# Router logits computed token-major in one PSUM bank, with the bank and job schedule of the tail renumbered

A Trainium2 kernel in raw Bass, reviewed for correctness before it was run.

## The reference

~~~python
import math
import jax, jax.numpy as jnp
from jax import lax
import numpy as np
D_MODEL = 1024
BATCH = 1
SEQ = 256
DEPTH = 1
DA_HEADS = 4
DA_HD = 64
DA_WIDTH = DA_HEADS * 2 * DA_HD
ML_HEADS = 4
ML_HD = 128
ML_WIDTH = ML_HEADS * ML_HD
CONV_W = 4
CHUNK = 64
Q_BLOCK = 128
N_GROUPS = 4
EXPERTS_PER_GROUP = 8
TOP_K = 2
D_EXPERT = 256
EPS = 1e-6
IN_SIZES = (DA_WIDTH, DA_WIDTH, DA_WIDTH,
            2 * ML_WIDTH, ML_WIDTH, ML_WIDTH,
            2 * ML_HEADS,
            D_MODEL, D_MODEL)
N_IN = sum(IN_SIZES)
kernel_name = 'hybrid_diffattn_mlstm_hmoe_adaln'
def rmsnorm(x, g):
    x32 = x.astype(jnp.float32)
    y = x32 * lax.rsqrt(jnp.mean(x32 * x32, axis=-1, keepdims=True) + EPS)
    return y.astype(x.dtype) * g
def alibi_slopes(n):
    return jnp.asarray(2.0 ** (-8.0 * np.arange(1, n + 1) / n), dtype=jnp.float32)
def causal_conv(x, w, b):
    K = w.shape[0]
    S = x.shape[1]
    xp = jnp.pad(x, ((0, 0), (K - 1, 0), (0, 0)))
    return sum(xp[:, j:j + S] * w[j] for j in range(K)) + b
def diff_attention(q, k, v, lam, lambda_init, head_gain):
    B, S = q.shape[:2]
    nb = S // Q_BLOCK
    slopes = alibi_slopes(DA_HEADS)
    scale = DA_HD ** -0.5
    qb = q.reshape(B, nb, Q_BLOCK, DA_HEADS, 2, DA_HD).swapaxes(0, 1)
    kpos = jnp.arange(S)
    def block(args):
        qi, bi = args
        s = jnp.einsum('bqhcd,bkhcd->bhcqk', qi, k).astype(jnp.float32) * scale
        qpos = bi * Q_BLOCK + jnp.arange(Q_BLOCK)
        dist = (qpos[:, None] - kpos[None, :]).astype(jnp.float32)
        s = s - (slopes[:, None, None] * dist)[None, :, None]
        s = jnp.where(dist >= 0, s, -jnp.inf)
        p = jax.nn.softmax(s, axis=-1)
        a = p[:, :, 0] - lam * p[:, :, 1]
        return jnp.einsum('bhqk,bkhe->bqhe', a.astype(v.dtype), v)
    o = lax.map(block, (qb, jnp.arange(nb)))
    o = o.swapaxes(0, 1).reshape(B, S, DA_HEADS, 2 * DA_HD)
    o = rmsnorm(o, head_gain) * (1.0 - lambda_init)
    return o.reshape(B, S, DA_WIDTH)
def mlstm(q, k, v, i_pre, f_pre):
    B, S, H, dh = q.shape
    nc = S // CHUNK
    f32 = jnp.float32
    k = k * dh ** -0.5
    logi = i_pre.astype(f32)
    logf = jax.nn.log_sigmoid(f_pre.astype(f32))
    def to_chunks(t):
        return t.reshape(B, nc, CHUNK, *t.shape[2:]).swapaxes(0, 1)
    xs = (to_chunks(q), to_chunks(k), to_chunks(v), to_chunks(logi), to_chunks(logf))
    causal = jnp.tril(jnp.ones((CHUNK, CHUNK), dtype=bool))
    def step(carry, inp):
        C, n, m = carry
        qc, kc, vc, li, lf = inp
        qc = qc.astype(f32); kc = kc.astype(f32); vc = vc.astype(f32)
        bh = jnp.cumsum(lf, axis=1).swapaxes(1, 2)
        ih = li.swapaxes(1, 2)
        g = bh[..., -1]
        Dm = bh[..., :, None] - bh[..., None, :] + ih[..., None, :]
        Dm = jnp.where(causal, Dm, -jnp.inf)
        inter = bh + m[..., None]
        mj = jnp.maximum(inter, Dm.max(-1))
        w_intra = jnp.exp(Dm - mj[..., None])
        w_inter = jnp.exp(inter - mj)
        qk = jnp.einsum('bjhd,bshd->bhjs', qc, kc) * w_intra
        num = (jnp.einsum('bhjs,bshe->bjhe', qk, vc)
               + jnp.einsum('bhed,bjhd->bjhe', C, qc) * w_inter.swapaxes(1, 2)[..., None])
        den = qk.sum(-1) + w_inter * jnp.einsum('bhd,bjhd->bhj', n, qc)
        denom = jnp.maximum(jnp.abs(den), jnp.exp(-mj)).swapaxes(1, 2)
        h = num / denom[..., None]
        a = g[..., None] - bh + ih
        m_new = jnp.maximum(g + m, a.max(-1))
        wa = jnp.exp(a - m_new[..., None])
        decay = jnp.exp(g + m - m_new)
        C_new = decay[..., None, None] * C + jnp.einsum('bhs,bshe,bshd->bhed', wa, vc, kc)
        n_new = decay[..., None] * n + jnp.einsum('bhs,bshd->bhd', wa, kc)
        return (C_new, n_new, m_new), h
    init = (jnp.zeros((B, H, dh, dh), f32), jnp.zeros((B, H, dh), f32), jnp.zeros((B, H), f32))
    _, hs = lax.scan(step, init, xs)
    return hs.swapaxes(0, 1).reshape(B, S, H, dh).astype(q.dtype)
def hier_moe(h, w_rg, b_rg, w_re, b_re, w_e1, w_e3, w_e2):
    B, S, D = h.shape
    f32 = jnp.float32
    t = h.reshape(-1, D)
    T = t.shape[0]
    g_logits = (t @ w_rg + b_rg).astype(f32)
    g_prob = jax.nn.softmax(g_logits, axis=-1)
    g_sel = jnp.argmax(g_logits, axis=-1)
    p_grp = jnp.take_along_axis(g_prob, g_sel[:, None], axis=1)[:, 0]
    e_logits = (t @ w_re + b_re).astype(f32).reshape(T, N_GROUPS, EXPERTS_PER_GROUP)
    e_sel = jnp.take_along_axis(e_logits, g_sel[:, None, None], axis=1)[:, 0]
    e_prob = jax.nn.softmax(e_sel, axis=-1)
    topv, topi = lax.top_k(e_prob, TOP_K)
    topv = topv / topv.sum(-1, keepdims=True)
    w_e = jnp.einsum('tke,tk->te', jax.nn.one_hot(topi, EXPERTS_PER_GROUP, dtype=f32), topv)
    gate = (jax.nn.one_hot(g_sel, N_GROUPS, dtype=f32)[:, :, None]
            * w_e[:, None, :] * p_grp[:, None, None]).astype(t.dtype)
    y = jnp.zeros_like(t)
    for gi in range(N_GROUPS):
        a = jnp.einsum('td,edf->tef', t, w_e1[gi])
        b = jnp.einsum('td,edf->tef', t, w_e3[gi])
        hid = jax.nn.silu(a) * b * gate[:, gi, :, None]
        y = y + jnp.einsum('tef,efd->td', hid, w_e2[gi])
    return y.reshape(B, S, D)
def setup_inputs(seed: int = 0) -> dict:
    key = jax.random.key(seed)
    ks = jax.random.split(key, 32)
    L, D, G, E, F = DEPTH, D_MODEL, N_GROUPS, EXPERTS_PER_GROUP, D_EXPERT
    nrm = lambda k, shape, s: jax.random.normal(k, shape, jnp.float32) * s
    f_bias = jnp.broadcast_to(jnp.linspace(3.0, 6.0, ML_HEADS, dtype=jnp.float32), (L, ML_HEADS))
    b_if = jnp.concatenate([nrm(ks[5], (L, ML_HEADS), 0.1),
                            f_bias + nrm(ks[6], (L, ML_HEADS), 0.1)], axis=-1)
    return {
        'x': nrm(ks[0], (BATCH, SEQ, D), 1.0),
        'c': nrm(ks[1], (BATCH, D), 1.0),
        'w_ada': nrm(ks[2], (L, D, 6 * D), 0.5 * D ** -0.5),
        'b_ada': nrm(ks[3], (L, 6 * D), 0.01),
        'norm1': 1.0 + nrm(ks[4], (L, D), 0.02),
        'w_in': nrm(ks[7], (L, D, N_IN), D ** -0.5),
        'b_if': b_if,
        'conv_w': nrm(ks[8], (L, CONV_W, 2 * ML_WIDTH), CONV_W ** -0.5),
        'conv_b': nrm(ks[9], (L, 2 * ML_WIDTH), 0.01),
        'lam_q1': nrm(ks[10], (L, DA_HD), 0.1),
        'lam_k1': nrm(ks[11], (L, DA_HD), 0.1),
        'lam_q2': nrm(ks[12], (L, DA_HD), 0.1),
        'lam_k2': nrm(ks[13], (L, DA_HD), 0.1),
        'diff_norm': 1.0 + nrm(ks[14], (L, 2 * DA_HD), 0.02),
        'mlstm_norm': 1.0 + nrm(ks[15], (L, ML_HD), 0.02),
        'w_br_a': nrm(ks[16], (L, DA_WIDTH, D), DA_WIDTH ** -0.5),
        'w_br_m': nrm(ks[17], (L, ML_WIDTH, D), ML_WIDTH ** -0.5),
        'w_out': nrm(ks[18], (L, D, D), D ** -0.5),
        'norm2': 1.0 + nrm(ks[19], (L, D), 0.02),
        'w_rg': nrm(ks[20], (L, D, G), D ** -0.5),
        'b_rg': nrm(ks[21], (L, G), 0.01),
        'w_re': nrm(ks[22], (L, D, G * E), D ** -0.5),
        'b_re': nrm(ks[23], (L, G * E), 0.01),
        'w_e1': nrm(ks[24], (L, G, E, D, F), D ** -0.5),
        'w_e3': nrm(ks[25], (L, G, E, D, F), D ** -0.5),
        'w_e2': nrm(ks[26], (L, G, E, F, D), F ** -0.5),
        'norm_f': 1.0 + nrm(ks[27], (D,), 0.02),
    }
def reference(x, c, w_ada, b_ada, norm1, w_in, b_if, conv_w, conv_b, lam_q1, lam_k1, lam_q2, lam_k2,
              diff_norm, mlstm_norm, w_br_a, w_br_m, w_out, norm2, w_rg, b_rg, w_re, b_re,
              w_e1, w_e3, w_e2, norm_f):
    B, S, D = x.shape
    cs = jax.nn.silu(c)
    split_idx = list(np.cumsum(IN_SIZES)[:-1])
    for l in range(DEPTH):
        mod = (cs @ w_ada[l] + b_ada[l])[:, None, :]
        sh1, sc1, gt1, sh2, sc2, gt2 = jnp.split(mod, 6, axis=-1)
        h = rmsnorm(x, norm1[l]) * (1.0 + sc1) + sh1
        proj = h @ w_in[l]
        da_q, da_k, da_v, ml_qk, ml_v, ml_o, ml_if, g_a, g_m = jnp.split(proj, split_idx, axis=-1)
        lambda_init = 0.8 - 0.6 * math.exp(-0.3 * l)
        lam = (jnp.exp(jnp.sum(lam_q1[l] * lam_k1[l])) - jnp.exp(jnp.sum(lam_q2[l] * lam_k2[l]))
               + lambda_init)
        y_a = diff_attention(da_q.reshape(B, S, DA_HEADS, 2, DA_HD),
                             da_k.reshape(B, S, DA_HEADS, 2, DA_HD),
                             da_v.reshape(B, S, DA_HEADS, 2 * DA_HD),
                             lam, lambda_init, diff_norm[l])
        qk = jax.nn.silu(causal_conv(ml_qk, conv_w[l], conv_b[l]))
        m_q, m_k = jnp.split(qk, 2, axis=-1)
        gates = ml_if + b_if[l]
        h_t = mlstm(m_q.reshape(B, S, ML_HEADS, ML_HD), m_k.reshape(B, S, ML_HEADS, ML_HD),
                    ml_v.reshape(B, S, ML_HEADS, ML_HD), gates[..., :ML_HEADS], gates[..., ML_HEADS:])
        o_gate = jax.nn.sigmoid(ml_o).reshape(B, S, ML_HEADS, ML_HD)
        y_m = rmsnorm(o_gate * h_t, mlstm_norm[l]).reshape(B, S, ML_WIDTH)
        merged = jax.nn.sigmoid(g_a) * (y_a @ w_br_a[l]) + jax.nn.sigmoid(g_m) * (y_m @ w_br_m[l])
        x = x + gt1 * (merged @ w_out[l])
        h2 = rmsnorm(x, norm2[l]) * (1.0 + sc2) + sh2
        x = x + gt2 * hier_moe(h2, w_rg[l], b_rg[l], w_re[l], b_re[l], w_e1[l], w_e3[l], w_e2[l])
    return rmsnorm(x, norm_f)
_drawn_inputs = setup_inputs
def setup_inputs(seed=0):
    import zlib
    import numpy as np
    out = dict(_drawn_inputs(seed))
    spreads = {}
    factors = {'b_ada': 4.398,
     'norm1': 6.064,
     'conv_b': 64.0,
     'lam_q1': 8.0,
     'lam_q2': 4.417,
     'diff_norm': 8.0,
     'mlstm_norm': 8.0,
     'norm2': 4.487,
     'b_rg': 8.0,
     'b_re': 8.0,
     'norm_f': 9.676}
    for name, (base, spread) in spreads.items():
        noise = np.random.default_rng([zlib.crc32(name.encode()), seed]).standard_normal(out[name].shape)
        drawn = base * np.exp(spread * noise) if base else spread * noise
        out[name] = __import__('jax').numpy.asarray(drawn.astype(out[name].dtype))
    for name, factor in factors.items():
        out[name] = (out[name] * factor).astype(out[name].dtype)
    return out
~~~

## The kernel before

This version passed the check below.

Parts that the change does not touch are left out, as marked.

~~~python
from contextlib import ExitStack
import numpy as np
import concourse.bass as bass
from concourse import mybir
F32 = mybir.dt.float32
F32R = mybir.dt.float32r
I32 = mybir.dt.int32
U32 = mybir.dt.uint32
ALU = mybir.AluOpType
ACT = mybir.ActivationFunctionType
AX = mybir.AxisListType
P = 128
D, T = 1024, 256
KD, TT = D // P, T // P
HEADS, DA_HD = 4, 64
EPS = 1e-6
G, E, F = 4, 8, 256
NE = G * E
QUAD = 4
NQ = NE // QUAD
CAP = P // QUAD
PASSES = T // CAP
LAMBDA_INIT = 0.8 - 0.6 * float(np.exp(-0.3 * 0))
NEG = -1.0e30
RING = 8
HI = 3
SLOTS = RING + HI + 1
UNIT = 2048
ROWS, NROWS = {}, 0
# ... lines 30 to 33 left out
C_Q, C_K, C_V, C_MQK, C_MV, C_MO, C_IF, C_GA, C_GM = 0, 512, 1024, 1536, 2560, 3072, 3584, 3592, 4616
# ... lines 35 to 47 left out
def unit_jobs():
    jobs = ["ada0"] * 4 + ["ada1"] * 4 + [f"qk{i}" for i in range(4)] + ["ada3"] * 4 + ["v0", "v1"]
    jobs += ["ml0", "ml1"] + ["ada4"] * 4 + ["ml2", "ml3", "mv0", "mv1"] + ["ada2"] * 4 + ["mo0", "mo1"]
    jobs += [f"ga{i}" for i in range(4)] + [f"gm{i}" for i in range(4)]
    return jobs + ["bra1", "bra3", "brm1", "brm3"] + ["ada5"] * 4 + [f"wo{i}" for i in range(4)]
UNITS = unit_list()
NPRE = len(UNITS)
DENSE = [n for n, (kind, _) in enumerate(UNITS) if kind != "ada"]
QUAD_UNITS = [(w, e) for w in ("w1", "w3", "w2") for e in range(QUAD)]
UP_UNITS = 8
QU = len(QUAD_UNITS)
XSLOTS = SLOTS + 4
LOOP = 4
assert LOOP * QU % XSLOTS == 0 and NQ % LOOP == 0
TURNS = LOOP * QU // XSLOTS
QUAD_POS = {u: i for i, u in enumerate(QUAD_UNITS)}
JOBS = (["cT", "ada0", "vT"] + [f"xT{i}" for i in range(4)] + ["adaT0", "ada1", "adaT1", "if"]
        + ["qk0", "ifT", "qk1", "qk2", "qk3"]
        + ["ada3", "v0", "adaT3", "v1"] + [f"s{i}" for i in range(8)] + ["ml0", "ml1", "ada4", "ml2", "ml3", "adaT4"]
        + ["cols", "Mb0", "Mb1", "mv0", "aT0", "aT1", "mv1", "rb", "ada2", "o0", "o1", "aT2", "mo0", "aT3", "mo1"]
        + ["ga0", "ga1", "gt1b0", "gt1b1", "ms0", "ms1", "ga2", "num0", "ms2", "num1", "ms3", "ga3", "num2", "num3"]
        + ["yaT0", "yaT1"] + [f"gm{i}" for i in range(4)] + ["ymT0", "ymT1"]
        + [f"bra{i}" for i in range(4)] + [f"brm{i}" for i in range(4)]
        + ["ada5", "wo0", "wo1", "wo2", "x2T0", "x2T1", "wo3", "x2T2", "lgT", "x2T3", "lg", "gt2b0", "gt2b1", "rank"])
UNIT_JOB = unit_jobs()
DENSE_JOB = [UNIT_JOB[n] for n in DENSE]
JOB = {n: i for i, n in enumerate(JOBS)}
CONSTS, NCONST = {}, 0
for _name, _shape in (("ident", (P,)), ("ones", (P,)), ("tri", (P,)), ("alibi", (HEADS, 384)), ("mask", (384,)),
                      ("slot", (TT, QUAD, CAP)), ("iota8", (TT, 8)), ("own", (32,))):
    CONSTS[_name] = (NCONST, _shape)
    NCONST += int(np.prod(_shape))
def constants():
    out = np.zeros((P, NCONST), np.float32)
    def put(name, value):
        c0, shape = CONSTS[name]
        out[:, c0:c0 + int(np.prod(shape))] = np.broadcast_to(value, (P,) + shape).reshape(P, -1)
    i = np.arange(P)
    put("ident", np.eye(P))
    put("ones", np.ones((P, P)))
    put("tri", (i[:, None] < i[None, :]) * 1.0)
    slopes = 2.0 ** (-8.0 * np.arange(1, HEADS + 1) / HEADS)
# ... lines 90 to 98 left out
def build(nc, t, out):
    with ExitStack() as ctx:
        def sb(name, shape, dt=F32):
            return ctx.enter_context(nc.sbuf_tensor(name, [P] + list(shape), dt))
        def sem(name):
            return ctx.enter_context(nc.semaphore(name))
        def both(name, shape):
            with nc.sbuf_tensor(name + "_r", [P] + list(shape), F32R) as rounded:
# ... lines 107 to 111 left out
        xn = sb("xn", [TT, D])
        hT, hT_lo = both("hT", [KD, T])
        qkT, yT_lo = both("qkT", [8, T])
        v = sb("v", [TT, 512])
# ... lines 116 to 121 left out
        WT = sb("WT", [2, 384])
        o = sb("o", [TT, 512])
        tmp = sb("tmp", [2, 512])
        vrows = sb("vrows", [P])
        cols = sb("cols", [NROWS])
        pcol = sb("pcol", [3, KD])
        w_if, w_if_lo = both("w_if", [KD, 8])
        w_if_hi = sb("w_if_hi", [KD, 8], F32R)
        b_r = sb("b_r", [G + NE])
        w_r = sb("w_r", [KD, G + NE])
        sm = sb("sm", [320])
        router = sb("router", [800])
        flag = sb("flag", [1], I32)
        idx = sb("idx", [2, TT, 8], U32)
        ga = gm
        gm2 = mqk
        sc = att[:, 0:1536].rearrange("p (b c n) -> p b c n", b=2, c=2)
        a_sb = xn[:].rearrange("p a n -> p (a n)")[:, 0:1536].rearrange("p (h n) -> p h n", h=HEADS)
        wts = [WT[:, 0], WT[:, 1], att[:, 1536:1920], att[:, 1920:2304]]
        aT = att[:, 2304:3072].rearrange("p (b n) -> p b n", b=2)
        gt1b = att[:, 0:1024]
        gt2b = att[:, 1024:2048]
        nfb = att[:, 2048:3072]
        lgT = tmp[:, 0, 0:T]
        yT, yT_hi = qkT, raw_r[:, :, 0:T]
        hT_hi = ring_r[:, SLOTS - 1, :].rearrange("p (k n) -> p k n", k=KD)
        merged_hi = hT_hi
        sig, act_a, hid = tmp[:, 0, 0:F], tmp[:, 0, F:2 * F], tmp[:, 1, 0:F]
        hidT = WT[:].rearrange("p b n -> p (b n)")[:, 0:2 * P].rearrange("p (f n) -> p f n", f=2)
        arow = sb("arow", [2, 256])
        rbias = sb("rbias", [G + NE])
        lamv = tmp[:, 0, 0:4 * DA_HD].rearrange("p (a n) -> p a n", a=4)
        spare = const[:, CONSTS["alibi"][0]:CONSTS["alibi"][0] + 1024]
        pone = spare[:, 0:256].rearrange("p (t e n) -> p t e n", t=TT, e=QUAD)
        pgate = spare[:, 256:512].rearrange("p (t e n) -> p t e n", t=TT, e=QUAD)
        ptg = spare[:, 512:1024].rearrange("p (b t n) -> p b t n", b=2, t=TT)
        grow = o[:].rearrange("p a (b n) -> p (a b) n", b=2)
        xg = raw[:, :, 0:256].rearrange("p k (b n) -> p b k n", b=2)
        outs = v
        outs2 = outs[:].rearrange("p a n -> p (a n)")
        junk = hT[:].rearrange("p a n -> p (a n)")
        def K(name):
            c0, shape = CONSTS[name]
# ... lines 165 to 169 left out
            return ap
        ident, ones = K("ident"), K("ones")
        def col(name, i=0, n=1):
            r0 = ROWS[name][0]
# ... lines 174 to 188 left out
            if len(shape) == 2:
                return ap.rearrange("p (a b) -> p a b", a=shape[0])
            if len(shape) == 3:
                return ap.rearrange("p (a b c) -> p a b c", a=shape[0], b=shape[1])
            return ap
        bank = [ctx.enter_context(nc.psum_tensor(f"bank{i}", [P, 512], F32)) for i in range(8)]
        bank_full = [sem(f"bank_full{i}") for i in range(8)]
        bank_free = [sem(f"bank_free{i}") for i in range(8)]
        def pb(job):
            return bank[JOB[job] % 8]
        def full(job):
            return bank_full[JOB[job] % 8], JOB[job] // 8 + 1
        def free(job):
            return bank_free[JOB[job] % 8], JOB[job] // 8 + 1
        def filled(ins, job):
            ins.then_inc(bank_full[JOB[job] % 8], 1)
        def release(ins, job):
            ins.then_inc(bank_free[JOB[job] % 8], 1)
        y_banks = [pb(job) for job in ("wo3", "x2T2", "lgT", "x2T3")]
        token_bank, up_bank, out_banks = pb("lg"), pb("gt2b0"), (pb("gt2b1"), pb("rank"))
        x_in, const_in, const2_in, c_in, vec_in, pcol_in, bc_in, nf_in, gt1_in, gt2_in, wr_in, out_done = (
            sem(n) for n in ("x_in", "const_in", "const2_in", "c_in", "vec_in", "pcol_in", "bc_in", "nf_in", "gt1_in",
                             "gt2_in", "wr_in", "out_done"))
        landed = [sem(f"landed{i}") for i in range(XSLOTS)]
        used = sem("used")
        dve_chain, act_chain = sem("dve_chain"), sem("act_chain")
        names = ["sq", "var", "std", "xn_r", "cols_r", "mod1", "gates", "gexp", "gln", "grows", "conv_out", "mqk_r",
                 "smax", "pexp", "a_r", "emn", "warg", "wexp", "pv", "h_sq", "var2", "std2", "hn_r", "var3", "std3",
                 "mod2", "mod2p", "wr_r", "merged", "lexp", "lam_e", "x2", "sq2", "var4", "std4", "x2n", "lg_r",
                 "rexp", "mask_r", "flag_r", "pads", "sq5", "var5", "std5", "y_out",
                 "g_full", "g_evac", "pg_ready", "pt_full", "pt_evac", "sig_r", "hid_done", "hT_evac",
                 "o_dve", "scat", "act_end", "dve_end", "moe_chain", "y_full", "r_chain", "w_hi", "w_lo", "h_hi",
                 "h_hi_dve", "h_lo", "if_hi", "y_lo", "m_hi", "m_lo", "r4"]
        s = {n: sem(n) for n in names}
        w_ada = t["w_ada"][0].rearrange("(k p) n -> p k n", p=P)
        w_in = t["w_in"][0].rearrange("(k p) n -> p k n", p=P)
        w_bra = t["w_br_a"][0].rearrange("(k p) n -> p k n", p=P)
# ... lines 226 to 234 left out
        def slot(i):
            return ring[:, i, :] if i < SLOTS else (hT, qkT, gm, mqk)[i - SLOTS][:].rearrange("p a n -> p (a n)")
        def unit(n, k):
            return slot(slot_of(n)).rearrange("p (k n) -> p k n", k=k)
# ... lines 239 to 242 left out
        def _(sp):
# ... lines 244 to 252 left out
                if kind == "ada":
                    i, k0 = c0
                    sp.dma_start(unit(n, 2), w_ada[:, k0:k0 + 2, i * D:(i + 1) * D]).then_inc(landed[slot_of(n)], 16)
                    continue
                k = 4 if kind in ("br_a", "br_m") else 8
                w = UNIT // k
                sp.dma_start(unit(n, k), src[kind][:, :, c0:c0 + w]).then_inc(landed[slot_of(n)], 16)
            def load(q, j, u):
                w, e = QUAD_UNITS[u]
                i = slot_of(NPRE + (j * QU + u) % XSLOTS)
                expert = w_e[w][q * QUAD + e] if isinstance(q, int) else \
                    w_e[w][bass.ds(q * QUAD + e, 1)].rearrange("a p n -> p (a n)")
                sp.dma_start(slot(i), expert).then_inc(landed[i], 16)
            def load_round(r, q0, first=0):
                for m in range(first, LOOP * QU):
                    sp.wait_ge(used, r * (LOOP * QU) + (m - XSLOTS + 1))
                    load(q0 + m // QU, m // QU, m % QU)
            last = [full(UNIT_JOB[NPRE + u - RING]) for u in range(RING)] + [full("wo3")] * (SLOTS - RING)
            last += [full("lgT"), full("brm3"), full("wo3"), (s["merged"], 4)]
            for m in range(XSLOTS):
                sp.wait_ge(*last[m])
                load(m // QU, m // QU, m % QU)
            load_round(0, 0, XSLOTS)
            with sp.Fori(1, NQ // LOOP) as r:
                load_round(r, r * LOOP)
            sp.wait_ge(s["flag_r"], 1)
            over = sp.value_load(flag[0:1, 0:1], min_val=0, max_val=1)
            with sp.If(over > 0):
                with sp.Fori(1, PASSES) as p:
                    with sp.Fori(0, NQ // LOOP) as r:
                        load_round(p * (NQ // LOOP) + r, r * LOOP)
            for tt in range(TT):
                for c in range(2):
                    sl = slice(512 * c, 512 * c + 512)
                    sp.wait_ge(s["y_out"], 2 * tt + c + 1)
                    sp.dma_start(out[0, tt * P:(tt + 1) * P, sl], x[:, tt, sl]).then_inc(out_done, 16)
            sp.wait_ge(out_done, 16 * 2 * TT)
# ... lines 290 to 298 left out
        def _(act):
# ... lines 300 to 332 left out
            act.wait_ge(s["mod1"], 2)
            for dst in (hT_hi, hT):
                for i in range(2):
                    act.wait_ge(*full(f"xT{i}"))
                    for j in range(2):
                        k = 2 * i + j
                        ins = act.activation(dst[:, k, :], pb(f"xT{i}")[:, j * T:(j + 1) * T], ACT.Identity,
                                             bias=S("B1", KD)[:, k:k + 1], scale=S("A1", KD)[:, k:k + 1])
                    if dst is hT:
                        release(ins, f"xT{i}")
                    else:
# ... lines 344 to 349 left out
            act.dma_start(b_r[:, 0:G], t["b_rg"][0].partition_broadcast(P)).then_inc(wr_in, 16)
            act.dma_start(b_r[:, G:G + NE], t["b_re"][0].partition_broadcast(P)).then_inc(wr_in, 16)
            act.dma_start(w_r[:, :, 0:G], t["w_rg"][0].rearrange("(k p) n -> p k n", p=P)).then_inc(wr_in, 16)
            act.dma_start(w_r[:, :, G:G + NE], t["w_re"][0].rearrange("(k p) n -> p k n", p=P)).then_inc(wr_in, 16)
            act.wait_ge(s["lam_e"], 1)
            act.activation(S("lexp", 2), S("ldot", 2), ACT.Exp).then_inc(s["lexp"], 1)
# ... lines 356 to 466 left out
            for i in range(4):
                act.wait_ge(s["merged"], i + 1)
                act.activation(merged_hi[:, 2 * i:2 * i + 2, :], ga[:, 2 * i:2 * i + 2, :], ACT.Copy).then_inc(s["m_hi"], 1)
            split(28)
# ... lines 471 to 541 left out
        def _(dve):
# ... lines 543 to 550 left out
            def rows(i):
                dve.wait_ge(*full(f"ada{i}"))
                if i >= 2:
                    last = {3: "adaT1", 4: "adaT0", 2: "adaT4", 5: "adaT3"}[i]
                    dve.wait_ge(*full(last))
                release(dve.tensor_copy(arow[:, i % 2, :], pb(f"ada{i}")[:, 0:256]), f"ada{i}")
            def columns(dst, i):
# ... lines 558 to 642 left out
            def scores(h):
                if h >= 2:
                    dve.wait_ge(s["a_r"], 2 * h - 2)
                for c in range(2):
# ... lines 647 to 652 left out
                    dve.tensor_reduce(S(f"nmx{h % 2}", 4)[:, 2 * c + 1:2 * c + 2], sc[:, h % 2, c, P:384], AX.X, ALU.max,
                                      negate=True).then_inc(s["smax"], 1)
            def combine(h):
                dve.wait_ge(s["pexp"], 2 * h + 2)
# ... lines 657 to 692 left out
            def own_columns(dst, i):
                mine = tmp[:, 1, 0:256].rearrange("p (q k) -> p q k", k=KD)
                link(dve.tensor_tensor(mine, arow[:, i % 2, :].rearrange("p (q k) -> p q k", k=KD),
                                       K("own").unsqueeze(2).to_broadcast([P, 32, KD]), ALU.mult))
# ... lines 697 to 722 left out
            dve.wait_ge(*full("rb"))
            release(dve.tensor_tensor(rbias[:], pb("rb")[:, 0:G + NE], b_r[:], ALU.add), "rb")
            dve.wait_ge(*free("rb"))
            for k in range(KD):
                dve.tensor_scalar(w_r[:, k, :], w_r[:, k, :], A2[:, k:k + 1], None, ALU.mult).then_inc(s["wr_r"], 1)
            dve.wait_ge(s["h_sq"], 1)
            dve.tensor_scalar(S("var2", 8), S("ms2", 8), 1.0 / P, EPS, ALU.mult, ALU.add).then_inc(s["var2"], 1)
# ... lines 730 to 793 left out
            for i in range(4):
# ... lines 795 to 798 left out
                dve.wait_ge(*free(job))
                own(dve.tensor_tensor(va, va, view, ALU.add), "merged", i + 1)
                if i:
                    merged_low(i - 1)
            merged_low(3)
            def residual(i):
# ... lines 805 to 807 left out
                g = gt1b[:, 256 * i:256 * i + 256].unsqueeze(1).to_broadcast([P, TT, 256])
                tv = tmp[:, 0, :].rearrange("p (t n) -> p t n", t=2)
                release(dve.tensor_tensor(tv, pb(f"wo{i}")[:].rearrange("p (t n) -> p t n", t=2), g, ALU.mult), f"wo{i}")
                dve.wait_ge(*free(f"wo{i}"))
                xv = x[:, :, 256 * i:256 * i + 256]
                own(dve.tensor_tensor(xv, xv, tv, ALU.add), "x2", i + 1)
            rows(5)
            for i in range(4):
                residual(i)
            dve.memset(ptg[:, 1], 0.0).then_inc(s["pt_evac"], 1)
            dve.memset(outs2, 0.0).then_inc(s["o_dve"], 1)
            dve.memset(hid, 0.0).then_inc(s["hid_done"], 1)
            dve.wait_ge(s["sq2"], 1)
            link(dve.tensor_reduce(S("ms4s", TT), S("ms4", 8).rearrange("p (i t) -> p t i", t=TT), AX.X, ALU.add))
            dve.tensor_scalar(S("var4", TT), S("ms4s", TT), 1.0 / D, EPS, ALU.mult, ALU.add).then_inc(s["var4"], 1)
            dve.wait_ge(s["std4"], 1)
            own(dve.reciprocal(S("r4", TT), S("std4", TT)), "r4", 1)
            lg, g8 = R("lg", TT, 36), R("g8", TT, 8)
            link(dve.memset(g8, -3.0e38))
            dve.wait_ge(*full("lgT"))
            release(dve.tensor_copy(lgT[0:G + NE, :], pb("lgT")[0:G + NE, 0:T]), "lgT")
            dve.wait_ge(*full("lg"))
            release(dve.tensor_tensor(lg, pb("lg")[:, 0:72].rearrange("p (t n) -> p t n", t=2),
                                      S("r4", TT).unsqueeze(2).to_broadcast([P, TT, 36]), ALU.mult), "lg")
            dve.wait_ge(*free("lg"))
            link(dve.tensor_tensor(lg, lg, rbias[:].unsqueeze(1).to_broadcast([P, TT, 36]), ALU.add))
            link(dve.tensor_copy(g8[:, :, 0:G], lg[:, :, 0:G]))
            g_top, e_top, esel = R("g_top", TT, 8), R("e_top", TT, 8), R("esel", TT, 8)
            for tt in range(TT):
                ins = dve.max(g_top[:, tt, :], g8[:, tt, :])
            link(ins)
            dve.tensor_scalar(R("ngmax", TT).unsqueeze(2), g_top[:, :, 0:1], -1.0, None, ALU.mult).then_inc(s["lg_r"], 1)
            for tt in range(TT):
                ins = dve.max_index(idx[:, 0, tt, :], g_top[:, tt, :], g8[:, tt, :])
            link(ins)
            gi, ei = R("gi", TT, 8), R("ei", TT, 8)
            link(dve.tensor_copy(gi, idx[:, 0]))
            ohg = R("ohg", TT, G)
            iota8 = K("iota8")
            link(dve.tensor_tensor(ohg, iota8[:, :, 0:G], gi[:, :, 0:1].to_broadcast([P, TT, G]), ALU.is_equal))
            prod = R("prod", TT, G, E)
            e_lg = lg[:, :, G:G + NE].rearrange("p t (g e) -> p t g e", g=G)
            link(dve.tensor_tensor(prod, e_lg, ohg.unsqueeze(3).to_broadcast([P, TT, G, E]), ALU.mult))
            link(dve.tensor_reduce(esel, prod.rearrange("p t g e -> p t e g"), AX.X, ALU.add))
# ... lines 852 to 863 left out
            link(dve.tensor_tensor(m8, oh1, oh2, ALU.add))
            mask = R("mask", TT, NE)
            own(dve.tensor_tensor(mask.rearrange("p t (g e) -> p t g e", g=G),
                                  ohg.unsqueeze(3).to_broadcast([P, TT, G, E]),
                                  m8.unsqueeze(2).to_broadcast([P, TT, G, E]), ALU.mult), "mask_r", 1)
            NX = NE + QUAD
            gate, rank = R("gate", TT, NX), R("rank", TT, NX)
            dve.wait_ge(*full("rank"))
            link(dve.scalar_tensor_tensor(out=rank[:, :, 0:NE], in0=pb("rank")[:, 0:2 * NE].rearrange("p (t n) -> p t n", t=2),
                                          scalar=1.0, in1=mask, op0=ALU.add, op1=ALU.mult))
            link(dve.tensor_scalar(rank[:, :, 0:NE], rank[:, :, 0:NE], -1.0, None, ALU.add))
            dve.tensor_tensor(pone[:], K("slot"), rank[:, :, 0:QUAD].unsqueeze(3).to_broadcast([P, TT, QUAD, CAP]),
                              ALU.is_equal).then_inc(s["moe_chain"], 1)
            link(dve.tensor_scalar(rank[:, :, NE:NX], rank[:, :, 0:QUAD], -float(CAP), None, ALU.add))
            dve.wait_ge(gt2_in, 16)
            spread(gt2b, 2)
# ... lines 880 to 889 left out
            link(dve.tensor_tensor(we, oh1, oh2, ALU.add))
            link(dve.tensor_tensor(R("g32", TT, NE).rearrange("p t (g e) -> p t g e", g=G),
                                   ohg.unsqueeze(3).to_broadcast([P, TT, G, E]),
                                   we.unsqueeze(2).to_broadcast([P, TT, G, E]), ALU.mult))
            link(dve.tensor_copy(gate[:, :, 0:NE], R("g32", TT, NE)))
            link(dve.tensor_copy(gate[:, :, NE:NX], gate[:, :, 0:QUAD]))
            dve.wait_ge(s["moe_chain"], 1)
            dve.tensor_tensor(pgate[:], pone[:], gate[:, :, 0:QUAD].unsqueeze(3).to_broadcast([P, TT, QUAD, CAP]),
                              ALU.mult).then_inc(s["pg_ready"], 1)
            release(dve.reduce_max(S("cmax", 1)[0:1, :], pb("rank")[0:1, 2 * NE:3 * NE], AX.X), "rank")
            dve.wait_ge(*free("rank"))
            dve.tensor_scalar(flag[0:1, :], S("cmax", 1)[0:1, :], CAP + 0.5, None, ALU.is_gt).then_inc(s["flag_r"], 1)
            MC = 2
            def one_hot(at, base, c0):
                dve.tensor_tensor(pone[:], K("slot"), rank[:, :, at].unsqueeze(3).to_broadcast([P, TT, QUAD, CAP]),
                                  ALU.is_equal).then_inc(s["moe_chain"], 1)
                dve.wait_ge(s["moe_chain"], base + c0)
# ... lines 907 to 931 left out
            with dve.If(over > 0):
                with dve.Fori(1, PASSES) as p:
                    dve.tensor_scalar(rank, rank, -float(CAP), None, ALU.add).then_inc(s["r_chain"], 1)
                    dve.wait_ge(s["r_chain"], p)
                    dve.tensor_copy(S("step", 1), ones[:, 0:1])
# ... lines 937 to 941 left out
            for tt in range(TT):
# ... lines 943 to 950 left out
                for c in range(2):
                    sl = slice(512 * c, 512 * c + 512)
                    dve.scalar_tensor_tensor(out=x[:, tt, sl], in0=y_banks[2 * tt + c][:], scalar=r5, in1=nfb[:, sl],
                                             op0=ALU.mult, op1=ALU.mult).then_inc(s["y_out"], 1)
        @block.tensor
        def _(pe):
            at = [0]
            def take(job):
                n = JOB[job]
                if n >= 8:
# ... lines 961 to 967 left out
            def ada(i):
                ps = take(f"ada{i}")
                for k0 in range(0, KD, 2):
                    w = next_unit(2)
                    for k in range(k0, k0 + 2):
                        for u in range(4):
                            ins = pe.matmul(ps[32 * u:32 * u + 32, 0:256], S("cs", 8)[:, k:k + 1].to_broadcast([P, 32]),
                                            w[:, k - k0, 256 * u:256 * u + 256], start=(k == 0), stop=(k == KD - 1),
                                            tile_position=(0, 32 * u))
                filled(ins, f"ada{i}")
            def ada_turn(i):
                ps = take(f"adaT{i}")
# ... lines 980 to 1069 left out
            for h in range(HEADS):
                for c in range(2):
                    ps = take(f"s{2 * h + c}")
                    r = slice(64 * c, 64 * c + 64)
                    pe.matmul(ps[:, 0:P], qkT[r, h, 0:P], qkT[r, 4 + h, 0:P], start=True, stop=True)
                    filled(pe.matmul(ps[:, P:384], qkT[r, h, P:T], qkT[r, 4 + h, :], start=True, stop=True),
                           f"s{2 * h + c}")
            for i in range(4):
# ... lines 1078 to 1080 left out
            ada_turn(4)
            ps = take("cols")
            pe.wait_ge(s["grows"], 1)
            pe.wait_ge(const2_in, 16)
            for j, row in enumerate((2, 0)):
                for tt in range(TT):
                    ins = pe.transpose(ps[:, 8 * j + 4 * tt:8 * j + 4 * tt + 4], grow[0:4, row, tt * P:(tt + 1) * P],
                                       ident[0:4, 0:4])
            filled(ins, "cols")
            for i in range(2):
                ps = take(f"Mb{i}")
                for j in range(2):
                    pick = ident[0:4, 2 * i + j:2 * i + j + 1].to_broadcast([4, P])
                    ins = pe.matmul(ps[:, j * T:(j + 1) * T], pick, grow[0:4, 3, :], start=True, stop=True)
                filled(ins, f"Mb{i}")
            proj("mv0", hsrc, next_dense(8))
            pe.wait_ge(*free("v0"))
            pe.wait_ge(*free("v1"))
            def transpose_a(h):
                ps = take(f"aT{h}")
                pe.wait_ge(s["a_r"], 2 * h + 2)
                for j in range(3):
                    ins = pe.transpose(ps[:, j * P:(j + 1) * P], a_sb[:, h, j * P:(j + 1) * P], ident)
                filled(ins, f"aT{h}")
            def times_v(h):
                pe.wait_ge(*free(f"aT{h}"))
                hs = slice(h * P, (h + 1) * P)
                ins = pe.matmul(po[0][:, hs], aT[:, h % 2, 0:P], v[:, 0, hs], start=True, stop=True)
                if h == 3:
                    filled(ins, "o0")
                pe.matmul(po[1][:, hs], aT[:, h % 2, P:2 * P], v[:, 0, hs], start=True, stop=False)
                ins = pe.matmul(po[1][:, hs], aT[:, h % 2, 2 * P:384], v[:, 1, hs], start=False, stop=True)
                if h < 3:
                    ins.then_inc(s["pv"], 1)
                else:
                    filled(ins, "o1")
            transpose_a(0)
            transpose_a(1)
            proj("mv1", hsrc, next_dense(8))
            ps = take("rb")
            pe.wait_ge(wr_in, 64)
            pe.wait_ge(s["mod2"], 1)
            for k in range(KD):
                ins = pe.matmul(ps[:, 0:G + NE], S("B2", KD)[:, k:k + 1].to_broadcast([P, P]), w_r[:, k, :],
                                start=(k == 0), stop=(k == KD - 1))
            filled(ins, "rb")
            ada(2)
            po = [take("o0"), take("o1")]
            times_v(0)
            times_v(1)
# ... lines 1131 to 1136 left out
            def mscores(h):
                ps = take(f"ms{h}")
                pe.wait_ge(s["mqk_r"], 4)
                pe.matmul(ps[:, 0:T], mqk[:, 4 + h, 0:P], mqk[:, h, :], start=True, stop=True)
                filled(pe.matmul(ps[:, T:384], mqk[:, 4 + h, P:T], mqk[:, h, P:T], start=True, stop=True), f"ms{h}")
            def numerator(h):
                ps = take(f"num{h}")
                pe.wait_ge(*free(f"ms{h}"))
                pe.wait_ge(*free("mv0"))
                pe.wait_ge(*free("mv1"))
                n = P + 1
                pe.matmul(ps[:, 0:n], wts[h][:, 0:P], vaug[:, 0, h, :], start=True, stop=True)
                pe.matmul(ps[:, n:2 * n], wts[h][:, P:T], vaug[:, 0, h, :], start=True, stop=False)
                filled(pe.matmul(ps[:, n:2 * n], wts[h][:, T:384], vaug[:, 1, h, :], start=False, stop=True),
                       f"num{h}")
            def gate_a(i):
# ... lines 1153 to 1167 left out
            for i in range(2):
                ps = take(f"yaT{i}")
                pe.wait_ge(*free("o0"))
                pe.wait_ge(*free("o1"))
                for j in range(2):
                    for tt in range(TT):
                        h = 2 * i + j
                        ins = pe.transpose(ps[:, j * T + tt * P:j * T + (tt + 1) * P], o[:, tt, h * P:(h + 1) * P], ident)
                filled(ins, f"yaT{i}")
            for i in range(4):
                proj_T(f"gm{i}", hsrc, next_dense(8))
            for i in range(2):
                ps = take(f"ymT{i}")
                pe.wait_ge(s["hn_r"], 2)
                for j in range(2):
                    for tt in range(TT):
                        h = 2 * i + j
                        ins = pe.transpose(ps[:, j * T + tt * P:j * T + (tt + 1) * P], osig[:, tt, h * P:(h + 1) * P],
                                           ident)
                filled(ins, f"ymT{i}")
            for name, y0 in (("a", 0), ("m", 4)):
                low = (s["y_lo"], 2 if name == "a" else 4)
# ... lines 1190 to 1198 left out
            def out_proj(i):
                proj(f"wo{i}", merged_src, next_dense(8))
            def turn_x(i):
                ps = take(f"x2T{i}")
                pe.wait_ge(s["x2"], i + 1)
                for j in range(2):
                    for tt in range(TT):
                        k = 2 * i + j
                        ins = pe.transpose(ps[:, j * T + tt * P:j * T + (tt + 1) * P], x[:, tt, k * P:(k + 1) * P], ident)
                filled(ins, f"x2T{i}")
            out_proj(0)
            out_proj(1)
            out_proj(2)
            turn_x(0)
            turn_x(1)
            out_proj(3)
            turn_x(2)
            pe.wait_ge(s["wr_r"], KD)
            pl = take("lgT")
            def logits(ks):
                for k in ks:
                    ins = pe.matmul(pl[0:G + NE, 0:T], w_r[:, k, :], hT[:, k, :], start=(k == 0), stop=(k == KD - 1))
                return ins
            for i in range(3):
                pe.wait_ge(*free(f"x2T{i}"))
                logits((2 * i, 2 * i + 1))
            turn_x(3)
            pe.wait_ge(*free("x2T3"))
            filled(logits((6, 7)), "lgT")
            ps = take("lg")
            pe.wait_ge(*free("lgT"))
            for tt in range(TT):
                ins = pe.transpose(ps[:, tt * 36:(tt + 1) * 36], lgT[0:G + NE, tt * P:(tt + 1) * P],
                                   ident[0:G + NE, 0:G + NE])
            filled(ins, "lg")
            ada_spread(5, 2, 0)
            ada_spread(5, 2, 1)
            ps = take("rank")
            pe.wait_ge(s["mask_r"], 1)
            m = R("mask", TT, NE)
            tri = K("tri")
            pe.matmul(ps[:, 0:NE], tri, m[:, 0, :], start=True, stop=True)
            pe.matmul(ps[:, NE:2 * NE], ones, m[:, 0, :], start=True, stop=False)
            pe.matmul(ps[:, NE:2 * NE], tri, m[:, 1, :], start=False, stop=True)
            pe.matmul(ps[0:1, 2 * NE:3 * NE], ones[:, 0:1], m[:, 0, :], start=True, stop=False)
            filled(pe.matmul(ps[0:1, 2 * NE:3 * NE], ones[:, 0:1], m[:, 1, :], start=False, stop=True), "rank")
            def scatter(b, stop):
                for tt in range(TT):
                    for c in range(2):
                        ins = pe.matmul(y_banks[2 * tt + c][:], ptg[:, b, tt, :], outs2[:, 512 * c:512 * c + 512],
                                        start=False, stop=stop, skip_group_check=True)
                    if stop:
                        ins.then_inc(s["y_full"], 1)
# ... lines 1252 to 1259 left out
            def turn(with_hidden):
                for tt in range(TT):
                    ins = pe.transpose(token_bank[:, tt * P:(tt + 1) * P], pgate[:, tt].rearrange("p a n -> p (a n)"), ident)
                if with_hidden:
                    for f in range(2):
                        ins = pe.transpose(token_bank[:, T + f * P:T + (f + 1) * P],
                                           hid.rearrange("p (q f) -> p f q", f=2)[:, f, :], ident)
                ins.then_inc(s["pt_full"], 1)
            def arrived(w, e, r, j):
# ... lines 1269 to 1292 left out
            def quad(r, j):
                it, b = r * LOOP + j, j % 2
                pe.wait_ge(s["g_evac"], it * 2 + 2)
                pe.wait_ge(s["hid_done"], it + 1)
                up("w1", r, j, b)
                pe.wait_ge(s["pg_ready"], it + 2)
                pe.wait_ge(s["pt_evac"], it + 2)
                gather(0)
                pe.wait_ge(s["o_dve"], it + 1)
                scatter(1 - b, False).then_inc(s["scat"], 1)
                pe.wait_ge(s["g_evac"], it * 2 + 3)
                gather(1)
                up("w3", r, j, b)
                pe.wait_ge(s["g_evac"], it * 2 + 4)
                pe.wait_ge(s["hid_done"], it + 2)
                turn(True)
                pe.wait_ge(s["hT_evac"], it + 1)
                down(r, j)
            pe.wait_ge(s["moe_chain"], 1)
            pe.wait_ge(s["x2n"], 2)
            gather(0)
            for job in ("wo3", "x2T2", "lgT", "x2T3"):
                pe.wait_ge(*free(job))
            def start_y(tt):
                for c in range(2):
                    pe.matmul(y_banks[2 * tt + c][:], ident, x[:, tt, 512 * c:512 * c + 512], start=True, stop=False,
                              skip_group_check=True)
            start_y(0)
            pe.wait_ge(s["g_evac"], 1)
            gather(1)
            start_y(1)
            pe.wait_ge(s["g_evac"], 2)
            pe.wait_ge(s["pg_ready"], 1)
            turn(False)
            for job in ("rank", "gt2b0", "gt2b1"):
                pe.wait_ge(*free(job))
            with pe.Fori(0, NQ // LOOP) as r:
                for j in range(LOOP):
                    quad(r, j)
            pe.wait_ge(s["flag_r"], 1)
# ... lines 1333 to 1339 left out
            pe.wait_ge(s["dve_end"], 1)
            scatter(1, True)
_INS = ['x', 'c', 'w_ada', 'b_ada', 'norm1', 'w_in', 'b_if', 'conv_w', 'conv_b', 'lam_q1', 'lam_k1', 'lam_q2',
        'lam_k2', 'diff_norm', 'mlstm_norm', 'w_br_a', 'w_br_m', 'w_out', 'norm2', 'w_rg', 'b_rg', 'w_re', 'b_re',
        'w_e1', 'w_e3', 'w_e2', 'norm_f']
def kernel(**inputs):
# ... lines 1346 to 1349 left out
    for name in _INS:
        a = np.ascontiguousarray(inputs[name])
        arrays[f"in_{name}"] = a
        aps[name] = nc.dram_tensor(f"in_{name}", a.shape, mybir.dt.from_np(a.dtype), kind="ExternalInput").ap()
    arrays["in_const"] = constants()
    aps["const"] = nc.dram_tensor("in_const", (P, NCONST), F32, kind="ExternalInput").ap()
    out = nc.dram_tensor("out_0", (1, T, D), F32, kind="ExternalOutput").ap()
# ... lines 1357 to 1360 left out
~~~

## The change

The router used to compute logits as [36, 256] in a bank of their own, copy them to SBUF as `lgT`, and transpose them back to token-major in a second bank. The new version swaps the operands, so that `hT` is stationary and `w_r` is moving. Each 128-token block then accumulates its 36 logits directly into its own columns of the "lg" bank. This drops the job `lgT`, one PSUM evacuation, two transposes and a round trip between the tensor and vector engines. The jobs `gt2b0`, `gt2b1` and `rank` move one bank down, and `y_banks` is renamed to match.

~~~diff
--- before.py
+++ after.py
@@ -67,9 +67,9 @@
         + ["cols", "Mb0", "Mb1", "mv0", "aT0", "aT1", "mv1", "rb", "ada2", "o0", "o1", "aT2", "mo0", "aT3", "mo1"]
         + ["ga0", "ga1", "gt1b0", "gt1b1", "ms0", "ms1", "ga2", "num0", "ms2", "num1", "ms3", "ga3", "num2", "num3"]
         + ["yaT0", "yaT1"] + [f"gm{i}" for i in range(4)] + ["ymT0", "ymT1"]
         + [f"bra{i}" for i in range(4)] + [f"brm{i}" for i in range(4)]
-        + ["ada5", "wo0", "wo1", "wo2", "x2T0", "x2T1", "wo3", "x2T2", "lgT", "x2T3", "lg", "gt2b0", "gt2b1", "rank"])
+        + ["ada5", "wo0", "wo1", "wo2", "x2T0", "x2T1", "wo3", "x2T2", "lg", "x2T3", "gt2b0", "gt2b1", "rank"])
 UNIT_JOB = unit_jobs()
 DENSE_JOB = [UNIT_JOB[n] for n in DENSE]
 JOB = {n: i for i, n in enumerate(JOBS)}
 CONSTS, NCONST = {}, 0
@@ -141,9 +141,8 @@
         aT = att[:, 2304:3072].rearrange("p (b n) -> p b n", b=2)
         gt1b = att[:, 0:1024]
         gt2b = att[:, 1024:2048]
         nfb = att[:, 2048:3072]
-        lgT = tmp[:, 0, 0:T]
         yT, yT_hi = qkT, raw_r[:, :, 0:T]
         hT_hi = ring_r[:, SLOTS - 1, :].rearrange("p (k n) -> p k n", k=KD)
         merged_hi = hT_hi
         sig, act_a, hid = tmp[:, 0, 0:F], tmp[:, 0, F:2 * F], tmp[:, 1, 0:F]
@@ -203,9 +202,9 @@
         def filled(ins, job):
             ins.then_inc(bank_full[JOB[job] % 8], 1)
         def release(ins, job):
             ins.then_inc(bank_free[JOB[job] % 8], 1)
-        y_banks = [pb(job) for job in ("wo3", "x2T2", "lgT", "x2T3")]
+        y_banks = [pb(job) for job in ("x2T1", "wo3", "x2T2", "x2T3")]
         token_bank, up_bank, out_banks = pb("lg"), pb("gt2b0"), (pb("gt2b1"), pb("rank"))
         x_in, const_in, const2_in, c_in, vec_in, pcol_in, bc_in, nf_in, gt1_in, gt2_in, wr_in, out_done = (
             sem(n) for n in ("x_in", "const_in", "const2_in", "c_in", "vec_in", "pcol_in", "bc_in", "nf_in", "gt1_in",
                              "gt2_in", "wr_in", "out_done"))
@@ -267,9 +266,9 @@
                 for m in range(first, LOOP * QU):
                     sp.wait_ge(used, r * (LOOP * QU) + (m - XSLOTS + 1))
                     load(q0 + m // QU, m // QU, m % QU)
             last = [full(UNIT_JOB[NPRE + u - RING]) for u in range(RING)] + [full("wo3")] * (SLOTS - RING)
-            last += [full("lgT"), full("brm3"), full("wo3"), (s["merged"], 4)]
+            last += [full("lg"), full("brm3"), full("wo3"), (s["merged"], 4)]
             for m in range(XSLOTS):
                 sp.wait_ge(*last[m])
                 load(m // QU, m // QU, m % QU)
             load_round(0, 0, XSLOTS)
@@ -823,10 +822,8 @@
             dve.wait_ge(s["std4"], 1)
             own(dve.reciprocal(S("r4", TT), S("std4", TT)), "r4", 1)
             lg, g8 = R("lg", TT, 36), R("g8", TT, 8)
             link(dve.memset(g8, -3.0e38))
-            dve.wait_ge(*full("lgT"))
-            release(dve.tensor_copy(lgT[0:G + NE, :], pb("lgT")[0:G + NE, 0:T]), "lgT")
             dve.wait_ge(*full("lg"))
             release(dve.tensor_tensor(lg, pb("lg")[:, 0:72].rearrange("p (t n) -> p t n", t=2),
                                       S("r4", TT).unsqueeze(2).to_broadcast([P, TT, 36]), ALU.mult), "lg")
             dve.wait_ge(*free("lg"))
@@ -1213,25 +1210,21 @@
             turn_x(1)
             out_proj(3)
             turn_x(2)
             pe.wait_ge(s["wr_r"], KD)
-            pl = take("lgT")
+            pl = take("lg")
             def logits(ks):
                 for k in ks:
-                    ins = pe.matmul(pl[0:G + NE, 0:T], w_r[:, k, :], hT[:, k, :], start=(k == 0), stop=(k == KD - 1))
+                    for tt in range(TT):
+                        ins = pe.matmul(pl[:, tt * 36:(tt + 1) * 36], hT[:, k, tt * P:(tt + 1) * P], w_r[:, k, :],
+                                        start=(k == 0), stop=(k == KD - 1), skip_group_check=True)
                 return ins
             for i in range(3):
                 pe.wait_ge(*free(f"x2T{i}"))
                 logits((2 * i, 2 * i + 1))
             turn_x(3)
             pe.wait_ge(*free("x2T3"))
-            filled(logits((6, 7)), "lgT")
-            ps = take("lg")
-            pe.wait_ge(*free("lgT"))
-            for tt in range(TT):
-                ins = pe.transpose(ps[:, tt * 36:(tt + 1) * 36], lgT[0:G + NE, tt * P:(tt + 1) * P],
-                                   ident[0:G + NE, 0:G + NE])
-            filled(ins, "lg")
+            filled(logits((6, 7)), "lg")
             ada_spread(5, 2, 0)
             ada_spread(5, 2, 1)
             ps = take("rank")
             pe.wait_ge(s["mask_r"], 1)
@@ -1310,9 +1303,9 @@
                 down(r, j)
             pe.wait_ge(s["moe_chain"], 1)
             pe.wait_ge(s["x2n"], 2)
             gather(0)
-            for job in ("wo3", "x2T2", "lgT", "x2T3"):
+            for job in ("x2T1", "wo3", "x2T2", "x2T3"):
                 pe.wait_ge(*free(job))
             def start_y(tt):
                 for c in range(2):
                     pe.matmul(y_banks[2 * tt + c][:], ident, x[:, tt, 512 * c:512 * c + 512], start=True, stop=False,
~~~

## The check

The check is the build for the chip, then a run in the instruction-level simulator with its race detector on. The run must end, and the outputs must be finite and agree with the reference within bounds. The ways it can end:

A. it passes
B. a data race: two accesses to the same memory (SBUF, PSUM or DRAM) that nothing orders, a PSUM bank conflict among them
C. a semaphore race: a wait that different increments can meet, or an increment or clear that is not ordered with a wait and can change what the wait sees
D. deadlock or hang: instructions wait on each other for ever, whether the build finds the cycle, the simulator stops, or the run times out
E. NaN or inf turns up in an output or on the way
F. wrong values: finite, but they differ from the reference by more than the check allows
G. a read of memory that was never written or still holds another tile's data, or an access out of bounds
H. the build refuses the kernel: no space, an operand or instruction that the hardware rules do not allow, or a check of the builder such as low-precision accumulation
I. the chip stops the program with an error

## The review, before the run

**Accumulation inside the "lg" bank (least trusted).** The new loop is `for k in ks: for tt in range(TT)`, writing `pl[:, tt * 36:(tt + 1) * 36]` with `start=(k == 0)`. Both token blocks write all 128 partitions of one bank, in columns 0:36 and 36:72. Two accumulation groups are therefore open together in the same bank and the same quadrants.

The Trainium skill's page "PSUM — Partial Sum Buffer" says a starting matmul clears the written-bits of the whole 2 KiB bank over the quadrants it writes, not just its own columns. The data stays, and the next non-starting matmul overwrites wherever the bit is clear. Issue order gives:

- k=0, tt=0, start: bank bits cleared; columns 0:36 = P0(k0), bits set.
- k=0, tt=1, start: bank bits cleared again, including 0:36; columns 36:72 = P1(k0), bits set.
- k=1, tt=0, no start: bits of 0:36 are clear, so the matmul **overwrites** with P0(k1). P0(k0) is lost.
- k=1, tt=1, no start: bits are set, so it adds correctly.
- k=2..7: both blocks add.

Tokens 128..255 get the full sum. Tokens 0..127 lose channels 0..127, one eighth of the contraction. `skip_group_check=True` only silences the check on open groups; it does not change the bits.

The other visible groups avoid this. `rank` and `numerator` finish one group before opening the next in the bank. `ada` interleaves across different quadrants. `start_y` gives each group its own bank.

**Size of the error.** `norm2` is scaled by 4.487, so logits have a spread of several units. A missing eighth of the variance is about 0.35 of that spread, well over one unit. The group argmax, the top-2 choice and the gates change for many of the first 128 tokens. The expert output is large with this norm scale, so output rows differ far beyond rounding. All values stay finite, and every byte read has been written.

**Bank map.** Indices after the change are x2T1=84, wo3=85, x2T2=86, lg=87, x2T3=88, gt2b0=89, gt2b1=90, rank=91. Modulo 8 they are 4,5,6,7,0,1,2,3. `y_banks` takes 4,5,6,0, `token_bank` 7, `up_bank` 1 and `out_banks` 2,3. All eight are distinct. Safe.

**Take order and counts.** The tensor engine takes x2T2, lg, x2T3, gt2b0, gt2b1, rank, the order of `JOBS`. `lg` needs `ada5` (79) free, which `rows(5)` releases before the residuals. x2T3, gt2b0, gt2b1 and rank need wo0, wo1, wo2 and x2T0, all released earlier. `full("lg")` is 87 // 8 + 1 = 11, matching the fills of bank 7. No cycle.

**hT reuse by the expert ring.** `last` now waits on `full("lg")`, set by the final logits matmul, which is the last router read of `hT`. Ordered as before.

**Bank 4 as a y bank.** `start_y` waits on `free("x2T1")`, and no later job maps to bank 4. Safe.

**Token bank.** DVE releases "lg" before producing `mask_r`. PE waits on `mask_r` for "rank" and later on `moe_chain`, so `turn` cannot overwrite logits still being read.

**w_r and hT readiness.** `wr_r >= KD` and `free(f"x2T{i}")` still precede the matmuls.

**Removal of lgT.** Its only shown users are deleted with it. `tmp[:, 0]` loses a writer and a reader and gains none.

**Shapes.** `hT[:, k, 128 tokens]` stationary against `w_r[:, k, :]` moving gives [128, 36]. DVE reads `pb("lg")[:, 0:72]` as (t n), which matches. The dtypes are the same pair as before with roles swapped.

Chances: A 4%, B 1%, C 1%, D 1%, E 1%, F 89%, G 1%, H 2%, I 0%.

Forecast: F.

## The result

The version gave wrong values.

~~~text
output 0 (1, 256, 1024): relative error 4.156e-01 (under 2e-2 is asked for); farthest at (0, 56, 543): -23.44869613647461 for 66.62667846679688
~~~

## The repair

A later version passed the same check. Against the failing version:

~~~diff
--- before.py
+++ after.py
@@ -1210,19 +1210,20 @@
             turn_x(1)
             out_proj(3)
             turn_x(2)
             pe.wait_ge(s["wr_r"], KD)
             pl = take("lg")
             def logits(ks):
                 for k in ks:
                     for tt in range(TT):
                         ins = pe.matmul(pl[:, tt * 36:(tt + 1) * 36], hT[:, k, tt * P:(tt + 1) * P], w_r[:, k, :],
-                                        start=(k == 0), stop=(k == KD - 1), skip_group_check=True)
+                                        start=(k == 0 and tt == 0), stop=(k == KD - 1),
+                                        skip_group_check=True)
                 return ins
             for i in range(3):
                 pe.wait_ge(*free(f"x2T{i}"))
                 logits((2 * i, 2 * i + 1))
             turn_x(3)
             pe.wait_ge(*free("x2T3"))
             filled(logits((6, 7)), "lg")
             ada_spread(5, 2, 0)
             ada_spread(5, 2, 1)
~~~

## Why

**The fault.** The failing version accumulates both token blocks in the one bank of "lg", with the loops nested in this order:

`for k in ks:`
`    for tt in range(TT):`
`        ins = pe.matmul(pl[:, tt * 36:(tt + 1) * 36], hT[:, k, tt * P:(tt + 1) * P], w_r[:, k, :],`
`                        start=(k == 0), stop=(k == KD - 1), skip_group_check=True)`

At k = 0 both values of `tt` start a group, and neither group is finished before the other starts. The outputs use disjoint columns, 0:36 and 36:72. They cover the same 128 partitions of the same bank, so they share all four quadrants. A starting matmul clears the written-bits over the whole 2 KiB bank in the quadrants it writes. It leaves the data in place.

**Order of events.** Write Pt(k) for the product of channel block k with token block t.

- k = 0, tt = 0 starts. Columns 0:36 hold P0(0) and their bits are set.
- k = 0, tt = 1 starts. All bits of the bank are cleared, those of 0:36 included. Columns 36:72 hold P1(0) and their bits are set.
- k = 1, tt = 0 does not start. The bits of 0:36 are clear, so P0(1) overwrites P0(0) and sets the bits.
- k = 1, tt = 1 adds to P1(0), because its bits are set.
- From k = 2 to k = 7 both blocks add.

Token block 0 ends with the sum of P0(1) to P0(7). Block 1 has all eight terms. By `turn_x`, k = 0 stands for channels 0 to 127 of `x`, so the router logits of tokens 0 to 127 lack one eighth of the contraction. The later code uses those logits for the group argmax, the expert selection and the gates. The wrong values are finite and travel on to the output.

The message agrees: relative error 4.156e-01 against 2e-2, with the farthest element at (0, 56, 543). Token 56 lies in the block that loses its first term.

**The repair.** The line that matters is `start=(k == 0 and tt == 0)`. Of the logits matmuls, only the first one issued now clears the bits. At k = 0, tt = 1 the matmul does not start, finds the bits of columns 36:72 clear, overwrites what an earlier job left there and sets the bits. From k = 1 on, both blocks find their bits set and add. The sum is now complete for both, so this cures the fault. The idiom rests on the two groups having disjoint columns, on the first matmul covering every quadrant that the second group writes, and on matmuls running in issue order.

`skip_group_check=True` only moved to a line of its own. It stands in both versions, so it neither caused the wrong sum nor removed it. The repair leaves the renumbered `JOBS`, the renamed `y_banks`, the `full("lg")` wait in `last` and the removal of `lgT` as they were, and the later version passes. None of them is the cause.

**What stays open.** The message gives one element and one overall error. It does not list which tokens were wrong, nor how many were sent to other experts. Whether the build would have refused the overlapping groups without `skip_group_check=True` was not run. Running all k for one `tt` before the other would also keep the groups apart, but the interleaving with `turn_x` would have to change; not run.

## On a chip

Yes, it would do harm on a chip: the first 128 tokens would get the same incomplete logits, and nothing would be reported. The Trainium skill's page "PSUM — Partial Sum Buffer" states this as measured on trn2: a second starting matmul in the same bank and quadrant makes the first group's next matmul overwrite its partial sum, and no error is raised. This kernel itself was not run on a chip.

## The review in hindsight

The review was right in letter and in cause. The deciding step was to write out the first four matmuls in issue order and follow the bits of columns 0:36 through each; the third gives "P0(k0) is lost." It did not treat disjoint columns as a safeguard, because the clearing works per bank and quadrant. It also did not take `skip_group_check=True` as proof that the overlap was harmless.

The comparison with `rank`, `numerator`, `ada` and `start_y` helped. It showed that each of those avoids two open groups in one bank and quadrant by another means, so the new loop was the odd one out.

The job indices 84 to 91, their banks, the count in `full("lg")` and the waits were worked out with real indices. The repair changed none of them, and the check passed. The claim that tokens 128 to 255 get the full sum follows from the bits, but the message names only token 56 and cannot confirm it.

## What to carry to other kernels

When a change packs several accumulations into one PSUM bank, list the matmuls in issue order and mark every one that starts a group. A start clears the written-bits of the whole bank in each quadrant it touches, so disjoint columns do not protect a group that is still open. Check that, among groups that share a quadrant of the bank, one is finished before the next starts. Where instead the first matmul alone starts and the other groups rely on clear bits, check that its output covers every quadrant they write, that the groups use disjoint columns (disjoint partitions within a quadrant are not enough), and that each later group's first matmul does find its bits clear. A flag that skips the group check changes none of this, so where one appears the bits need to be traced by hand.
